# A change to a kernel

A Trainium2 kernel in raw Bass. Each change is traced through the code before it is run; then its result is given, and at the end why.

## The inputs

From the reference program:

~~~python
D_MODEL = 1024
BATCH = 1
SEQ = 256
DEPTH = 2
HEAD_DIM = 64
MIX_WIDTH = D_MODEL
DIFF_WIDTH = MIX_WIDTH // 2
MOBA_WIDTH = MIX_WIDTH - DIFF_WIDTH
DIFF_HEADS = DIFF_WIDTH // (2 * HEAD_DIM)
DIFF_V_DIM = 2 * HEAD_DIM
MOBA_HEADS = MOBA_WIDTH // HEAD_DIM
PROJ_WIDTH = 3 * DIFF_WIDTH + 3 * MOBA_WIDTH
N_BIAS_HEADS = DIFF_HEADS + MOBA_HEADS
D_FF = ((8 * D_MODEL // 3 + 127) // 128) * 128
CONV_WIDTH = 3
DIFF_Q_BLOCK = 128
MOBA_BLOCK = 256
MOBA_TOPK = 3
MOBA_Q_CHUNK = 64
REL_BUCKETS = 32
REL_MAX_EXACT = REL_BUCKETS // 2
REL_MAX_DISTANCE = 1024
NORM_EPS = 1e-6
GRID_W = 64
CTX_LEN = 256
MIX_WIDTH_2 = D_MODEL
A_HEADS = MIX_WIDTH_2 // (2 * HEAD_DIM)
A_WIDTH = A_HEADS * HEAD_DIM
DECAY_LORA = 64
ICLR_LORA = 64
GATE_LORA = 128
B_HEADS = MIX_WIDTH_2 // (2 * HEAD_DIM)
B_KV_HEADS = 2
WINDOW = 128
BLOCK = 128
C_HEADS = MIX_WIDTH_2 // (2 * HEAD_DIM)
NA_KH = 8
NA_KW = 16
NA_QC = 16
NA_KC = 32
D_HEADS = MIX_WIDTH_2 // (2 * HEAD_DIM)
D_KV_HEADS = 2
def setup_inputs(seed=0):
    out = dict(first_inputs(seed))
    for name, value in second_inputs(seed + 1).items():
        if name != "x":
            out[name + "_2"] = value
    return out
def setup_inputs(seed=0):
    import zlib
    import numpy as np
    out = dict(_drawn_inputs(seed))
    spreads = {}
    factors = {'ln_attn_g': 3.881,
     'qk_norm_g': 5.699,
     'diff_subln_g': 6.801,
     'ln_ffn_g': 4.736,
     'conv_b': 4.69,
     'g_post_mix_2': 13.652,
     'g_pre_ff_2': 11.17,
     'g_post_ff_2': 16.459,
     'a_w2_2': 22.273,
     'a_a0_2': 6.065,
     'a_gn_w_2': 24.531,
     'a_gn_b_2': 56.944,
     'b_sink_2': 45.798,
     'c_rpb_2': 10.391,
     'd_q_gain_2': 8.0,
     'd_k_gain_2': 8.0,
     'a_k_k_2': 2.757,
     'a_r_k_2': 4.145}
    for name, (base, spread) in spreads.items():
        noise = np.random.default_rng([zlib.crc32(name.encode()), seed]).standard_normal(out[name].shape)
        drawn = base * np.exp(spread * noise) if base else spread * noise
        out[name] = __import__('jax').numpy.asarray(drawn.astype(out[name].dtype))
    for name, factor in factors.items():
        out[name] = (out[name] * factor).astype(out[name].dtype)
    return out
~~~

## The kernel

This version passes the check below. Parts that the changes do not touch are left out, as marked.

~~~python
import math
from contextlib import ExitStack
import numpy as np
import concourse.bass as bass
from concourse import mybir
F32 = mybir.dt.float32
U8 = mybir.dt.uint8
R32 = mybir.dt.float32r
ALU = mybir.AluOpType
ACT = mybir.ActivationFunctionType
AX_X = mybir.AxisListType.X
P = 128
D = 1024
KT = D // P
SEQ = 256
TT = SEQ // P
DEPTH = 2
# ... lines 18 to 20 left out
D_FF = 2816
FT = D_FF // P
# ... lines 23 to 27 left out
A_IN = 1920
AT = A_IN // P
EPS = 1e-6
# ... lines 31 to 35 left out
NCH = 2 * SEQ // CH
# ... lines 37 to 39 left out
HIGH = 3
SLOT = 4 * 512
GRID_W, NA_KH, NA_KW = 64, 8, 16
# ... lines 43 to 103 left out
def first_and_second_block(nc, I, consts, out):
    with ExitStack() as ctx:
# ... lines 106 to 108 left out
        def sem(name):
            if name not in made:
                made[name] = ctx.enter_context(nc.semaphore(name))
            return made[name]
# ... lines 113 to 117 left out
        mod = sb("mod", [P, DEPTH, 6 * KT, 2])
# ... lines 119 to 131 left out
        half = sb("half", [P, 4 * NCH])
# ... lines 133 to 139 left out
        ident, head_ones, flip64, ones = const("ident"), const("head_ones"), const("flip64"), const("ones")
        stat_at = [0]
        def stats(n):
            at = stat_at[0]
            stat_at[0] += n
            assert stat_at[0] <= 1460
            return stat[:, at:at + n]
        class Region:
            def __init__(self, at=0, slots=0):
                self.at, self.end = at, n_arena + slots * SLOT
            def take(self, *shape):
                n = int(np.prod(shape))
                v = arena[:, self.at:self.at + n]
                self.at += n
                assert self.at <= self.end, self.at
                if len(shape) == 2:
                    v = v.rearrange("p (a b) -> p a b", a=shape[0])
                elif len(shape) == 3:
                    v = v.rearrange("p (a b c) -> p a b c", a=shape[0], b=shape[1])
                elif len(shape) == 4:
                    v = v.rearrange("p (a b c d) -> p a b c d", a=shape[0], b=shape[1], c=shape[2])
                return v
# ... lines 162 to 173 left out
        acc_at, tr_at, sc_at = {}, {}, {}
        fills = [0, 0, 0]
        def stage(key, acc=0, tr=0, sc=0):
# ... lines 177 to 180 left out
        acc_full, tr_full, sc_full = sem("acc_full"), sem("tr_full"), sem("sc_full")
# ... lines 182 to 184 left out
        POOLS = {"acc": (banks, acc_full, acc_drained), "tr": (trs, tr_full, tr_drained), "sc": (scs, sc_full, sc_drained)}
        def bank(pool, f):
            return POOLS[pool][0][f % len(POOLS[pool][0])]
        def claim(pe, pool, f):
            b, _, drained = POOLS[pool]
            if f >= len(b):
                pe.wait_ge(drained[f % len(b)], f // len(b))
            return b[f % len(b)]
        def filled(eng, pool, f):
            b, full, _ = POOLS[pool]
            eng.wait_ge(full, f + 1)
            return b[f % len(b)]
        def drain(pool, f):
            _, _, drained = POOLS[pool]
            return drained[f % len(drained)]
        def wait_drained(eng, pool, f):
            _, _, drained = POOLS[pool]
            eng.wait_ge(drained[f % len(drained)], f // len(drained) + 1)
        chunks = []
        release = []
        chunk_at = {}
# ... lines 206 to 208 left out
        def r32(v):
            row = arena.shape[1]
            p0, at = v.offset // row, v.offset % row
            last = at + sum(step * (n - 1) for step, n in list(v.ap)[1:])
            i = max(n for n, a in enumerate(edges) if a <= at)
            assert last < edges[i + 1], (at, last)
            width = edges[i + 1] - edges[i]
            return bass.AP(tensor=windows[i][:, :].tensor, offset=p0 * width + at - edges[i], ap=[[width, v.ap[0][1]]] + list(v.ap)[1:])
# ... lines 217 to 229 left out
        def plan_feat(key, w, cols, fills_of):
            chunk_at[key] = len(chunks)
            view = w.rearrange("(k p) n -> p k n", p=P)
            for (c0, c1), f in zip(cols, fills_of):
                chunks.append(view[:, :, c0:c1])
                release.append((acc_full, f))
# ... lines 236 to 280 left out
        def ahead_act(act, g):
            g = min(g, chunk_at["out2_0"] - 1) if held[0] else g
            while splits["high"] < len(split_chunks) and split_chunks[splits["high"]] <= g:
                n = splits["high"]
                c = split_chunks[n]
                wait_landed(act, c)
                if n >= HIGH:
                    act.wait_ge(*release[split_chunks[n - HIGH]])
                act.activation(r32(high_slot(c)[:, 0:size(c)]), raw_slot(c)[:, 0:size(c)], ACT.Copy).then_inc(high_made, 1)
                splits["high"] += 1
# ... lines 291 to 299 left out
        def parts(pe, g):
            pe.wait_ge(split_made, split_no[g] + 1)
            return shaped(high_slot(g), g), shaped(raw_slot(g), g)
        def both(pair, cut):
            return tuple(r32(cut(x)) for x in pair)
        def mm3(pe, ps, a, b, first, last):
            (ah, al), (bh, bl) = a, b
            pe.matmul(ps, ah, bh, start=first, stop=False)
            pe.matmul(ps, ah, bl, start=False, stop=False)
            return pe.matmul(ps, al, bh, start=False, stop=last)
# ... lines 310 to 313 left out
        norm_n = {}
# ... lines 315 to 317 left out
        def pairs(ncols):
            return [(c, min(c + 256, ncols)) for c in range(0, ncols, 256)]
# ... lines 320 to 362 left out
        EIGHTHS, ET = 8, FT2 // 8
# ... lines 364 to 375 left out
        plan_norm(("mix", 1, 1))
        plan_norm(("mix", 1, 0))
# ... lines 378 to 385 stand in the diff
        stage("attD", acc=16, tr=16, sc=8)
# ... lines 387 to 399 left out
        xn = r1.take(TT, D)
        at1 = r1.at
        hT = r1.take(KT, SEQ), r1.take(KT, SEQ)
        yT1 = hT
        at_gate = r1.at
# ... lines 405 to 409 left out
        prob = r1.take(2, 2, 512)
# ... lines 411 to 417 stand in the diff
        r0 = Region(at_att)
# ... lines 419 to 425 left out
        hankel = r0.take(N_BIAS, SEQ)
# ... lines 427 to 530 stand in the diff
                    if ready:
                        ready(k0 + kn)
                    for n, tt in enumerate(tts):
                        ps = claim(pe, "acc", f + n) if k0 == 0 else bank("acc", f + n)
                        for k in range(kn):
                            ins = mm3(pe, ps[:, 0:width], lhsT(k0 + k, tt), both(w, lambda v: v[:, k, :]),
                                      k0 + k == 0, k0 + k == kts - 1)
                        if k0 + kn == kts:
                            ins.then_inc(acc_full, 1)
                    if k0 + kn < kts:
                        ins.then_inc(chunk_read, 1)
                    g += 1
                f += len(tts)
        def tok_walk(eng, ahead, key, kts, blocks, evacuate=None, last=True):
            g = chunk_at[key]
            for b in range(blocks):
                n = -(-kts // 4)
                for i in range(n - 1):
                    ahead(eng, g + i + HIGH)
                if evacuate:
                    evacuate(b)
# ... lines 552 to 559 stand in the diff
                for kt in range(KT):
                    x = rhs(kt)
                    ins = mm3(pe, ps[:, 0:x[0].shape[1]], both(w, lambda v: v[:, kt, (i % 2) * P:(i % 2 + 1) * P]), x,
                              kt == 0, kt == KT - 1)
                ins.then_inc(acc_full, 1)
# ... lines 565 to 804 left out
            dve.tensor_copy(pcol[:, 0, :], filled(dve, "tr", f)[:, 0:P]).then_inc(drain("tr", f), 1)
# ... lines 806 to 808 left out
                dve.tensor_copy(pcol[:, groups[0]:groups[-1] + 1, :], filled(dve, "tr", f)[:, 0:n * P].rearrange("p (a b) -> p a b", a=n))\
# ... lines 810 to 828 left out
            dve.tensor_scalar(neg_sink[:, :], bcast[:, 2:10], -1.0, None, ALU.mult).then_inc(drain("acc", acc_at["bcast"]), 1)
            f = acc_at["t5"]
            dve.tensor_copy(t5_vec[0:N_BIAS, :], filled(dve, "acc", f)[0:N_BIAS, 0:384]).then_inc(drain("acc", f), 1)
        def t5_dve(dve):
            dve.wait_ge(keep_landed, 16)
            dve.tensor_copy(pairs8[:, :, :].rearrange("p a b -> p (a b)"), const("pairs")).then_inc(pairs8_set, 1)
# ... lines 835 to 878 left out
        def ada_gains(dve, att, l):
            wait_drained(dve, "tr", att.ada_tr[att.ada.index(N_ADA * (l + 1) - 1)])
            for w, (pre, post) in enumerate([("g_pre_mix_2", "g_post_mix_2"), ("g_pre_ff_2", "g_post_ff_2")]):
                scale, gate = mod[:, l, (3 * w + 1) * KT:(3 * w + 2) * KT, :], mod[:, l, (3 * w + 2) * KT:(3 * w + 3) * KT, :]
# ... lines 883 to 886 left out
        QK = {0: 0, 1: 1, 3: 2, 4: 3}
        PREV = {1: 0, 2: 1, 4: 3, 5: 4}
# ... lines 889 to 910 stand in the diff
                        wait_drained(pe, "acc", acc_at[("qkv", l)] + 2 * PREV[cb] + tt)
# ... lines 912 to 915 left out
                        ins.then_inc(tr_full, 1)
# ... lines 917 to 1030 left out
        def yT1_act(act, l):
            act.wait_ge(sub_gain_set, 1)
            for g in range(4):
                ps = filled(act, "tr", tr_at[("yT1", l)] + g)
                dst = yT1[0][:, 2 * g:2 * g + 2, :].rearrange("p a b -> p (a b)")
                act.activation(r32(dst), ps[:, :], ACT.Identity, scale=yT1_gain(l, g)).then_inc(yT1_high, 1)
        def yT1_dve(dve, l):
            dve.wait_ge(sub_gain_set, 1)
            for g in range(4):
                f = tr_at[("yT1", l)] + g
                ps = filled(dve, "tr", f)
                hi, lo = (v[:, 2 * g:2 * g + 2, :].rearrange("p a b -> p (a b)") for v in yT1)
                dve.wait_ge(yT1_high, 4 * l + g + 1)
                dve.scalar_tensor_tensor(r32(lo), ps[:, :], yT1_gain(l, g), r32(hi), ALU.mult, ALU.subtract).then_inc(drain("tr", f), 1)
        def out1_pe(pe, l):
            for g in (2, 3):
# ... lines 1047 to 1070 stand in the diff
        def conv_col(l, j, i, s):
            return col("conv_w", (l * CONV + j) * 2 * FT + s * FT + i)
        def up1_act(act, l):
            for i in range(FT + 2):
                n = FT * l + i
                if i < FT:
# ... lines 1077 to 1079 left out
                    for s in range(2):
                        act.activation(conv[:, i % 2, s, :], ps[:, s * SEQ:(s + 1) * SEQ], ACT.Identity,
                                       bias=col("conv_b", l * 2 * FT + s * FT + i), scale=conv_col(l, 2, i, s)).then_inc(conv_scaled, 1)
# ... lines 1083 to 1103 left out
        def up1_pool(pool, l):
            for i in range(FT + 2):
                n = FT * l + i
                if i < FT:
                    pool.wait_ge(act_done, n + 1)
                    pool.tensor_tensor(gT[1][:, i, :], act_g[:, i % 2, :], conv[:, i % 2, 1, :], ALU.mult).then_inc(g_full, 1)
                if i >= 2:
                    pool.wait_ge(g_high, n - 1)
# ... lines 1112 to 1119 stand in the diff
        yT = uT
# ... lines 1121 to 1200 left out
        def mod_mul(l, w, s):
            return lambda kt: mod_gain[:, l, w, kt, s:s + 1]
# ... lines 1203 to 1211 stand in the diff
                f = acc_at["projA"] + i
                act.activation(pA[:, i, :], filled(act, "acc", f)[:, :], ACT.Identity,
                               scale=shift_mid[:, i:i + 1]).then_inc(shift_scaled, 1)
                if i % 2 == 1 or i == AT - 1:
                    ahead_act(act, chunk_at["projA"] + i // 2 + HIGH)
            for i, func in ((12, ACT.Tanh), (14, ACT.Sigmoid)):
                wait_drained(act, "acc", acc_at["projA"] + i)
# ... lines 1219 to 1262 left out
        def dup_heads(ps, n=2):
# ... lines 1264 to 1329 left out
                dve.tensor_tensor(r32(lo), ps[:, :].rearrange("p (a b) -> p a b", a=4), r32(hi), ALU.subtract).then_inc(drain("tr", f), 1)
# ... lines 1331 to 1342 left out
            dve.tensor_scalar(kk_ss[:, :], filled(dve, "acc", f)[:, 0:32], 1e-24, None, ALU.max).then_inc(drain("acc", f), 1)
# ... lines 1344 to 1352 left out
                dve.tensor_tensor(kk[:, j, :], kk[:, j, :], ps[:, :], ALU.mult).then_inc(drain("tr", f), 1)
# ... lines 1354 to 1710 left out
                dve.tensor_tensor(lc[0][:, j, :], filled(dve, "acc", f)[:, :], vf[:, j, :], ALU.mult).then_inc(drain("acc", f), 1)
# ... lines 1712 to 1714 left out
                dve.tensor_tensor(a, a, filled(dve, "acc", f + 1)[:, :], ALU.mult).then_inc(drain("acc", f + 1), 1)
# ... lines 1716 to 1802 left out
                        dve.tensor_tensor(self.o[:, t, cols], bank("acc", f)[:, :], self.gate_of(t)[:, cols], ALU.mult).then_inc(drain("acc", f), 1)
# ... lines 1804 to 1863 left out
        def hidden_dve(dve, key, n0, n, place):
            for i in range(n + 1):
                if i < n:
                    lo = place(i)[1]
                    wait_drained(dve, "acc", acc_at[key] + i)
                    dve.tensor_tensor(lo, lo, lo, ALU.mult).then_inc(hid_squared, 1)
                if i:
                    hi, lo = place(i - 1)
                    dve.wait_ge(hid_high, n0 + i)
                    dve.tensor_tensor(r32(lo), lo, r32(hi), ALU.subtract).then_inc(hid_ready, 1)
                if i < n and i % 2:
                    ahead_dve(dve, chunk_at[key] + i // 2 + HIGH)
# ... lines 1876 to 1885 stand in the diff
                else:
                    pe.wait_ge(hid_ready, e * ET)
# ... lines 1888 to 1899 left out
        def ff0_vector(dve, post):
# ... lines 1901 to 1906 left out
            post.vector_rounds(dve, ("ff2", EIGHTHS - 1))
# ... lines 1908 to 1914 stand in the diff
                     lambda n: pe.wait_ge(hid_ready, FT2 + n))
# ... lines 1916 to 1925 left out
        ckT = r5.take(4, S2)
# ... lines 1927 to 1959 left out
        def near_pe(pe):
            pe.wait_ge(near_landed, 16 * 32)
            for i in range(8):
                ps = claim(pe, "acc", acc_at["near"] + i)
                pe.matmul(ps[:, :], flip64, hankels[i // 4][:, 2 * (i % 4):2 * (i % 4) + 2, :].rearrange("p a b -> p (a b)"),
                          start=True, stop=True).then_inc(acc_full, 1)
        def near_used(eng):
            eng.wait_ge(acc_full, acc_at["near"] + 4)
        def near_dve(dve, banks):
            for i in banks:
                f = acc_at["near"] + i
# ... lines 1971 to 1986 stand in the diff
                ps = claim(pe, "tr", tr_at["proj1"] + n)
                for j in range(nh // 2):
                    ins = pe.transpose(ps[:, j * P:(j + 1) * P], x[:, j * P:(j + 1) * P], ident)
# ... lines 1990 to 2002 stand in the diff
            def d_units(units):
# ... lines 2004 to 2017 left out
            for n, (x, f, nh, c, lat) in enumerate(D_UNITS):
# ... lines 2019 to 2022 left out
                else:
                    t = tr_at["proj1"] + n
                    act.activation(dqT[:, :, n * P:(n + 1) * P], filled(act, "tr", t)[:, :].rearrange("p (a b) -> p a b", a=4),
                                   ACT.Copy, scale=SCALE).then_inc(drain("tr", t), 1)
        def proj1_pool(pool):
            for n, (x, f, nh, c, lat) in enumerate(D_UNITS):
                pool.wait_ge(d_mean, n + 1)
# ... lines 2030 to 2036 stand in the diff
# ... lines 2037 to 2088 left out
                dve.tensor_tensor(r32(lo), ps[:, :], r32(hi), ALU.subtract).then_inc(drain("tr", f), 1)
# ... lines 2090 to 2097 left out
        ff1 = Post("ff1", 1, 1, (0,), o_ff1, gate_ff, diag_ff, None, after_norm(("ff", 1, 0)), "ff2_1", FT2)
        def ctx_ready(eng, tt=TT - 1):
            eng.wait_ge(ctx_landed, 16)
        def mod_norms(l, w):
            out = []
            for s in ((1, 0) if (l, w) != (1, 1) else (0,)):
                if (l, w) == (0, 0):
                    ready = ctx_ready if s else stream_ready(DEPTH, "attn")
                else:
                    post = {(0, 1): mix0, (1, 0): ff0, (1, 1): mix1}[l, w]
                    ready = lambda eng, tt=TT - 1, post=post, s=s: post.updated(eng, s, tt)
                dst = uT1 if (l, w) == (1, 1) else tuple(v[:, :, SEQ:] if s == 0 else v[:, :, 0:SEQ] for v in uT)
                out.append((("ff" if w else "mix", l, s), h_ctx if s else h_lat, ready, mod_mul(l, w, s), mod_shift(l, w, s), dst))
            return out
        out_stored = sem("out_stored")
        def stream_ready(l, which):
            def ready(eng, tt=TT - 1):
                if l == 0 and which == "attn":
                    eng.wait_ge(x_landed, 16)
                    return
                f = acc_at[("out1", l)] if which == "ffn" else acc_at[("down1", l - 1)]
                for i in range(3 + tt):
                    wait_drained(eng, "acc", f + i)
            return ready
# ... lines 2122 to 2133 stand in the diff
        @block.sync
        def _(sp):
# ... lines 2136 to 2151 left out
        def _(pool):
# ... lines 2153 to 2179 left out
            ff1.pool_gate(pool)
# ... lines 2181 to 2190 stand in the diff
                    norm_scalar(act, ("qkv", l), first_norm(l, "attn"))
# ... lines 2192 to 2194 left out
                ahead_act(act, chunk_at[("out1", l)] + HIGH - 1)
# ... lines 2196 to 2203 stand in the diff
            att_bc.scalar(act)
            yTB_act(act)
            act.dma_start(lora[:, 0, :], I["a_w2_2"][0].rearrange("d l c -> (d l) c")).then_inc(lora_landed, 16)
            act.dma_start(lora[:, 1, :], I["a_a2_2"][0].rearrange("d l c -> (d l) c")).then_inc(lora_landed, 16)
# ... lines 2208 to 2230 left out
        @block.tensor
# ... lines 2232 to 2238 stand in the diff
                if l == 0:
                    t5_pe(pe)
                    later_params_pe(pe)
# ... lines 2242 to 2252 stand in the diff
            att_bl.tensor(pe)
# ... lines 2254 to 2261 left out
            pe.wait_ge(yA_low, 4)
# ... lines 2263 to 2274 stand in the diff
                wait_drained(pe, "tr", tr_at["proj1"] + n)
# ... lines 2276 to 2279 left out
            yT2_pe(pe, (att_c, att_d))
# ... lines 2281 to 2295 stand in the diff
                ahead_dve(dve, chunk_at[("qkv", l)] + HIGH - 1)
# ... lines 2297 to 2302 left out
                    ada_gains(dve, att[("att1", l)], 0)
# ... lines 2304 to 2316 stand in the diff
            att_bl.vector(dve)
# ... lines 2318 to 2326 left out
            scan_over(dve)
# ... lines 2328 to 2348 stand in the diff
_INS = ["x", "ln_attn_g", "w_in", "qk_norm_g", "diff_lambda", "diff_subln_g", "w_out", "ln_ffn_g", "w_up", "conv_w",
# ... lines 2350 to 2370 left out
~~~

## The check

Each version is built for the chip and then run in the instruction-level simulator with its race detector on. The run must end, and the outputs must be finite and agree with the reference within bounds. A version can fail by a data race, a semaphore race, a deadlock, NaN or inf, wrong values, a read of memory that it has not written, or a refusal by the build. The simulator fills memory that was never written with NaN and refuses most reads of bytes that still belong to an earlier tile.

## Change 1, to the kernel above

~~~diff
--- before.py
+++ after.py
@@ -378,8 +378,8 @@
         stage("near", acc=8)
         stage("proj1", acc=4 + 4 + 4 + 2 + 4, tr=6)
         f = acc_at["proj1"]
-        plan_feat("proj1", I["w_in_odd_2"][0][:, 0:1024], pairs(1024), [f + 2, f + 4, f + 6, f + 8])
-        chunk_at["proj1_k"] = chunk_at["proj1"] + 2
+        plan_feat("proj1_k", I["w_in_odd_2"][0][:, 512:1024], pairs(512), [f + 2, f + 4])
+        plan_feat("proj1", I["w_in_odd_2"][0][:, 0:512], pairs(512), [f + 6, f + 8])
         plan_tok("proj1_tok", I["w_in_odd_2"][0][:, 1024:2304], KT, f + 8, [ALL, LATS, ALL])
         stage("gate_mix1", acc=2)
         stage("attC", acc=16, tr=16, sc=8)
@@ -411,7 +411,7 @@
         probT = r1.take(2, 1024)
         y1 = r1.take(TT, D)
         mod_row = r1.take(512)
-        r1b = Region(at_gate)
+        r1b = Region(at1 + 2 * KT * 2 * SEQ)
         gT = r1b.take(FT, SEQ), r1b.take(FT, SEQ)
         conv = r1b.take(2, 2, SEQ)
         act_g = r1b.take(2, SEQ)
@@ -427,104 +427,107 @@
         def first_const(name):
             at, n = FIRST_AT[name]
             return first[:, at:at + n]
-        norm_ss = norm_ms = norm_rs = stats(2 * 16)
-        norm_summed, norm_mean, norm_rstd, norm_xn = (
-            sem("norm_summed"), sem("norm_mean"), sem("norm_rstd"), sem("norm_xn"))
-        norm_high_set, norm_done = sem("norm_high_set"), sem("norm_done")
-        norm_highs = [0]
+        norm_ms = norm_rs = stats(2 * 16)
+        norm_summed, norm_rstd, norm_xn = sem("norm_summed"), sem("norm_rstd"), sem("norm_xn")
+        norm_high_set, mod_norm_done = sem("norm_high_set"), sem("mod_norm_done")
         dve_chain = sem("dve_chain")
         chain = [0]
         def link(dve, ins):
             chain[0] += 1
             ins.then_inc(dve_chain, 1)
             dve.wait_ge(dve_chain, chain[0])
-        def norm_act(act, key, src, ready, gain, shift, dst):
-            n = norm_n[key]
+        def norm_tile(key, tt):
+            return 2 * norm_n[key] + tt
+        def norm_fill(key, tt, half):
+            return tr_at[("norm", key)] + 2 * tt + half
+        def norm_square(act, norm, tt):
+            key, src, ready, gain, shift, dst = norm
+            n = norm_tile(key, tt)
+            ready(act, tt)
+            act.activation(dst[0][:, 4 * tt:4 * tt + 4, :], src[:, tt, :].rearrange("p (a b) -> p a b", b=SEQ), ACT.Square,
+                           scale=D ** -0.5, accum_out=norm_ms[:, n:n + 1]).then_inc(norm_summed, 1)
+        def norm_pool(pool, key):
             for tt in range(TT):
-                ready(act, tt)
-                act.activation(dst[0][:, 4 * tt:4 * tt + 4, :], src[:, tt, :].rearrange("p (a b) -> p a b", b=SEQ), ACT.Square,
-                               accum_out=norm_ss[:, 2 * n + tt:2 * n + tt + 1]).then_inc(norm_summed, 1)
-        def norm_pool(pool, key):
-            n = norm_n[key]
-            pool.wait_ge(norm_mean, n + 1)
-            pool.tensor_tensor(norm_rs[:, 2 * n:2 * n + 2], norm_ms[:, 2 * n:2 * n + 2], half[:, 0:2],
-                               ALU.pow).then_inc(norm_rstd, 1)
-        def norm_high(act, key, src, ready, gain, shift, dst):
-            for g in range(4):
-                f = tr_at[("norm", key)] + g
-                if shift and g % 2 == 0:
+                n = norm_tile(key, tt)
+                pool.wait_ge(norm_summed, n + 1)
+                pool.tensor_scalar(norm_rs[:, n:n + 1], norm_ms[:, n:n + 1], EPS, -0.5, ALU.add, ALU.pow).then_inc(norm_rstd, 1)
+        def norm_scale(dve, norm, tt):
+            key, src, ready, gain, shift, dst = norm
+            n = norm_tile(key, tt)
+            ready(dve, tt)
+            if norm_n[key]:
+                before = [k for k in norm_n if norm_n[k] == norm_n[key] - 1][0]
+                dve.wait_ge(tr_full, norm_fill(before, tt, 1) + 1)
+            dve.wait_ge(norm_rstd, n + 1)
+            dve.tensor_scalar(xn[:, tt, :], src[:, tt, :], norm_rs[:, n:n + 1], None, ALU.mult).then_inc(norm_xn, 1)
+        def norm_turn(pe, key, tt):
+            pe.wait_ge(norm_xn, norm_tile(key, tt) + 1)
+            for half in range(2):
+                ps = claim(pe, "tr", norm_fill(key, tt, half))
+                for k in range(4):
+                    kt = 4 * half + k
+                    ins = pe.transpose(ps[:, k * P:(k + 1) * P], xn[:, tt, kt * P:(kt + 1) * P], ident)
+                ins.then_inc(tr_full, 1)
+        def norm_quarter(norm, tt, half):
+            key, src, ready, gain, shift, dst = norm
+            hi, lo = (v[:, 4 * half:4 * half + 4, tt * P:(tt + 1) * P] for v in dst)
+            cols = [(4 * half + k, slice(k * P, (k + 1) * P)) for k in range(4)]
+            return norm_fill(key, tt, half), hi, lo, cols
+        def norm_high(act, norm, tt):
+            key, src, ready, gain, shift, dst = norm
+            if shift:
+                f, hi, lo, cols = norm_quarter(norm, tt, 1)
+                ps = filled(act, "tr", f)
+                for k, (kt, c) in enumerate(cols):
+                    ins = act.activation(lo[:, k, :], ps[:, c], ACT.Identity, bias=shift(kt), scale=gain(kt))
+                ins.then_inc(drain("tr", f), 1)
+            for half in range(2):
+                f, hi, lo, cols = norm_quarter(norm, tt, half)
+                if shift:
                     wait_drained(act, "tr", f)
+                    ins = act.activation(r32(hi), lo, ACT.Copy)
                 else:
                     ps = filled(act, "tr", f)
-                for i in range(2):
-                    kt = 2 * g + i
-                    hi, lo = r32(dst[0][:, kt, :]), dst[1][:, kt, :]
-                    if shift and g % 2 == 0:
-                        ins = act.activation(hi, lo, ACT.Copy)
-                    elif shift:
-                        x = ps[:, i * SEQ:(i + 1) * SEQ]
-                        act.activation(lo, x, ACT.Identity, bias=shift(kt), scale=gain(kt))
-                        ins = act.activation(hi, x, ACT.Identity, bias=shift(kt), scale=gain(kt))
-                    else:
-                        ins = act.activation(hi, ps[:, i * SEQ:(i + 1) * SEQ], ACT.Identity, scale=gain(kt))
-                ins.then_inc(norm_high_set if not shift or g % 2 == 0 else drain("tr", f), 1)
-        def norm_dve(dve, key, src, ready, gain, shift, dst):
-            n = norm_n[key]
-            dve.wait_ge(norm_summed, 2 * n + 2)
-            dve.tensor_scalar(norm_ms[:, 2 * n:2 * n + 2], norm_ss[:, 2 * n:2 * n + 2], 1.0 / D, EPS,
-                              ALU.mult, ALU.add).then_inc(norm_mean, 1)
-            ready(dve)
-            if n:
-                dve.wait_ge(tr_full, tr_at[("norm", [k for k in norm_n if norm_n[k] == n - 1][0])] + 4)
-            dve.wait_ge(norm_rstd, n + 1)
-            for tt in range(TT):
-                dve.tensor_scalar(xn[:, tt, :], src[:, tt, :], norm_rs[:, 2 * n + tt:2 * n + tt + 1], None,
-                                  ALU.mult).then_inc(norm_xn, 1)
-            for g in range(5 if shift else 4):
-                f = tr_at[("norm", key)] + g
-                if shift and g in (0, 2):
-                    ps = filled(dve, "tr", f)
-                    for i in range(2):
-                        kt = 2 * g + i
-                        ins = dve.tensor_scalar(dst[1][:, kt, :], ps[:, i * SEQ:(i + 1) * SEQ], gain(kt), shift(kt), ALU.mult, ALU.add)
-                    ins.then_inc(drain("tr", f), 1)
-                if shift and g:
-                    if g % 2:
-                        norm_highs[0] += 1
-                        dve.wait_ge(norm_high_set, norm_highs[0])
-                    else:
-                        wait_drained(dve, "tr", f - 1)
-                    for i in range(2):
-                        hi, lo = (v[:, 2 * g - 2 + i, :] for v in dst)
-                        ins = dve.tensor_tensor(r32(lo), lo, r32(hi), ALU.subtract)
-                    ins.then_inc(norm_done, 1)
-                if not shift:
-                    norm_highs[0] += 1
-                    dve.wait_ge(norm_high_set, norm_highs[0])
-                    for i in range(2):
-                        kt = 2 * g + i
-                        hi, lo = (v[:, kt, :] for v in dst)
-                        dve.scalar_tensor_tensor(r32(lo), bank("tr", f)[:, i * SEQ:(i + 1) * SEQ], gain(kt), r32(hi), ALU.mult, ALU.subtract)\
-                           .then_inc(drain("tr", f) if i else norm_done, 1)
-        def norm_pe(pe, key):
-            n = norm_n[key]
-            for g in range(4):
-                f = tr_at[("norm", key)] + g
-                ps = claim(pe, "tr", f)
-                for i in range(2):
-                    for tt in range(TT):
-                        if g == 0 and i == 0:
-                            pe.wait_ge(norm_xn, 2 * n + tt + 1)
-                        kt = 2 * g + i
-                        ins = pe.transpose(ps[:, i * SEQ + tt * P:i * SEQ + (tt + 1) * P],
-                                           xn[:, tt, kt * P:(kt + 1) * P], ident)
-                ins.then_inc(tr_full, 1)
-        def norm_wait(pe, key):
-            pe.wait_ge(norm_done, 4 * norm_n[key] + 4)
-            wait_drained(pe, "tr", tr_at[("norm", key)] + 3)
-        def tok_gemm(pe, key, f, kts, blocks, lhsT, ready=None):
+                    for k, (kt, c) in enumerate(cols):
+                        ins = act.activation(r32(hi[:, k, :]), ps[:, c], ACT.Identity, scale=gain(kt))
+                ins.then_inc(norm_high_set, 1)
+        def norm_low(dve, norm, tt, half):
+            key, src, ready, gain, shift, dst = norm
+            f, hi, lo, cols = norm_quarter(norm, tt, half)
+            if shift and half == 0:
+                ps = filled(dve, "tr", f)
+                for k, (kt, c) in enumerate(cols):
+                    ins = dve.tensor_scalar(lo[:, k, :], ps[:, c], gain(kt), shift(kt), ALU.mult, ALU.add)
+                ins.then_inc(drain("tr", f), 1)
+            dve.wait_ge(norm_high_set, 2 * norm_tile(key, tt) + half + 1)
+            if shift:
+                wait_drained(dve, "tr", f)
+                dve.tensor_tensor(r32(lo), lo, r32(hi), ALU.subtract).then_inc(mod_norm_done, 1)
+            else:
+                for k, (kt, c) in enumerate(cols):
+                    ins = dve.scalar_tensor_tensor(r32(lo[:, k, :]), bank("tr", f)[:, c], gain(kt), r32(hi[:, k, :]), ALU.mult, ALU.subtract)
+                ins.then_inc(drain("tr", f), 1)
+        def norm_dve(dve, *norms):
+            for norm in norms:
+                norm_scale(dve, norm, 0)
+                if not norm[4]:
+                    norm_low(dve, norm, 0, 0)
+                norm_scale(dve, norm, 1)
+                for tt in range(TT):
+                    for half in range(2):
+                        if norm[4] or tt or half:
+                            norm_low(dve, norm, tt, half)
+        def norm_ready(pe, key, tt, half):
+            if key[0] in ("mix", "ff"):
+                first_mod = min(n for k, n in norm_n.items() if k[0] in ("mix", "ff"))
+                pe.wait_ge(mod_norm_done, 4 * (norm_n[key] - first_mod) + 2 * tt + half + 1)
+            else:
+                wait_drained(pe, "tr", norm_fill(key, tt, half))
+        def tok_gemm(pe, key, f, kts, blocks, lhsT, ready=None, before=None):
             g = chunk_at[key]
-            for tts in blocks:
+            for b, tts in enumerate(blocks):
+                if before:
+                    before(b)
                 for k0 in range(0, kts, 4):
                     w = parts(pe, g)
                     kn, width = chunks[g].shape[1], chunks[g].shape[2]
@@ -552,8 +555,23 @@
                 if last or b + 1 < blocks:
                     ahead(eng, g + n - 1 + HIGH)
                 g += n
-        def feat_gemm(pe, key, f, n, rhs):
-            for i in range(n):
+        def feat_gemm_by_stream(pe, key, f, n, norm, turns):
+            for s, cols in ((1, slice(0, SEQ)), (0, slice(SEQ, 2 * SEQ))):
+                for i in range(n):
+                    if s and i in turns:
+                        norm_turn(pe, norm(0), turns[i])
+                    w = parts(pe, chunk_at[key] + i // 2)
+                    ps = claim(pe, "acc", f + i) if s else bank("acc", f + i)
+                    for kt in range(KT):
+                        if i == 0 and kt % 4 == 0:
+                            for tt in range(TT):
+                                norm_ready(pe, norm(s), tt, kt // 4)
+                        ins = mm3(pe, ps[:, cols], both(w, lambda v: v[:, kt, (i % 2) * P:(i % 2 + 1) * P]),
+                                  both(uT, lambda v: v[:, kt, cols]), kt == 0, kt == KT - 1)
+                    if not s:
+                        ins.then_inc(acc_full, 1)
+        def feat_gemm(pe, key, f, n, rhs, start=0):
+            for i in range(start, n):
                 if i % 2 == 0:
                     w = parts(pe, chunk_at[key] + i // 2)
                 ps = claim(pe, "acc", f + i)
@@ -889,22 +907,29 @@
         qk_squared, qk_mean, qk_rstd = sem("qk_squared"), sem("qk_mean"), sem("qk_rstd")
         qk_ss = qk_ms = qk_rs = stats(8 * 8)
         def qkv_pe(pe, l):
-            norm_wait(pe, ("attn", l))
+            norm = ("attn", l)
             g = chunk_at[("qkv", l)]
             for cb in range(6):
                 f = acc_at[("qkv", l)] + 2 * cb
-                for k0 in (0, 4):
-                    w = parts(pe, g)
-                    g += 1
-                    for tt in range(TT):
-                        ps = claim(pe, "acc", f + tt) if k0 == 0 else bank("acc", f + tt)
-                        for k in range(4):
-                            x = both(hT, lambda v: v[:, k0 + k, tt * P:(tt + 1) * P])
-                            ins = mm3(pe, ps[:, :], x, both(w, lambda v: v[:, k, :]), k0 + k == 0, k0 + k == KT - 1)
-                        if k0:
-                            ins.then_inc(acc_full, 1)
-                    if k0 == 0:
+                if cb == 0:
+                    order = [(k0, tt) for tt in range(TT) for k0 in (0, 4)]
+                else:
+                    order = [(k0, tt) for k0 in (0, 4) for tt in range(TT)]
+                for n, (k0, tt) in enumerate(order):
+                    if cb == 0:
+                        norm_ready(pe, norm, tt, k0 // 4)
+                    w = parts(pe, g + k0 // 4)
+                    ps = claim(pe, "acc", f + tt) if k0 == 0 else bank("acc", f + tt)
+                    for k in range(4):
+                        x = both(hT, lambda v: v[:, k0 + k, tt * P:(tt + 1) * P])
+                        ins = mm3(pe, ps[:, :], x, both(w, lambda v: v[:, k, :]), k0 + k == 0, k0 + k == KT - 1)
+                    if k0:
+                        ins.then_inc(acc_full, 1)
+                    elif tt == TT - 1:
                         ins.then_inc(chunk_read, 1)
+                    if cb == 0 and n == 0:
+                        norm_turn(pe, norm, 1)
+                g += 2
                 if cb in PREV:
                     for tt in range(TT):
                         u = 2 * QK[PREV[cb]] + tt
@@ -1047,24 +1072,28 @@
                 wait_drained(pe, "tr", tr_at[("yT1", l)] + g)
             tok_gemm(pe, ("out1", l), acc_at[("out1", l)], KT, [LAT] * 2,
                      lambda kt, tt: both(yT1, lambda v: v[:, kt, tt * P:(tt + 1) * P]))
-        def add_dve(dve, key, kts):
+        def add_dve(dve, key, kts, after=None):
             def add(hf):
                 for tt in range(TT):
                     f = acc_at[key] + 2 * hf + tt
                     ps = filled(dve, "acc", f)
                     x = h_lat[:, tt, hf * 512:(hf + 1) * 512]
                     dve.tensor_tensor(x, x, ps[:, :], ALU.add).then_inc(drain("acc", f), 1)
+                if after:
+                    after(hf)
             tok_walk(dve, ahead_dve, key, kts, 2, add, last=False)
         conv_scaled, act_done, g_full, g_high, g_done = (
             sem("conv_scaled"), sem("act_done"), sem("g_full"), sem("g_high"), sem("g_done"))
         def up1_pe(pe, l):
-            norm_wait(pe, ("ffn", l))
             for i in range(FT):
                 w = parts(pe, chunk_at[("up1", l)] + i)
                 f = acc_at[("up1", l)] + i
                 ps = claim(pe, "acc", f)
                 for s in range(2):
                     for kt in range(KT):
+                        if i == 0 and s == 0 and kt % 4 == 0:
+                            for tt in range(TT):
+                                norm_ready(pe, ("ffn", l), tt, kt // 4)
                         ins = mm3(pe, ps[:, s * SEQ:(s + 1) * SEQ], both(w, lambda v: v[:, kt, s, :]), both(hT, lambda v: v[:, kt, :]),
                                   kt == 0, kt == KT - 1)
                 ins.then_inc(acc_full, 1)
@@ -1112,8 +1141,13 @@
                     lo = gT[1][:, i - 2, :]
                     pool.tensor_tensor(r32(lo), lo, r32(gT[0][:, i - 2, :]), ALU.subtract).then_inc(g_done, 1)
         def down1_pe(pe, l):
+            def turn_context(block):
+                if l == DEPTH - 1 and block == 1:
+                    for tt in range(TT):
+                        norm_turn(pe, ("mix", 0, 1), tt)
             tok_gemm(pe, ("down1", l), acc_at[("down1", l)], FT, [LAT] * 2,
-                     lambda kt, tt: both(gT, lambda v: v[:, kt, tt * P:(tt + 1) * P]), lambda n: pe.wait_ge(g_done, FT * l + n))
+                     lambda kt, tt: both(gT, lambda v: v[:, kt, tt * P:(tt + 1) * P]), lambda n: pe.wait_ge(g_done, FT * l + n),
+                     turn_context)
         S2 = 2 * SEQ
         r2 = Region(at1)
         uT = r2.take(KT, S2), r2.take(KT, S2)
@@ -1203,9 +1237,8 @@
         shift_mid = stats(AT)
         shift_mid_set, shift_scaled, lora_in = sem("shift_mid_set"), sem("shift_scaled"), sem("lora_in")
         def projA_pe(pe):
-            for s in (1, 0):
-                norm_wait(pe, ("mix", 0, s))
-            feat_gemm(pe, "projA", acc_at["projA"], AT, lambda kt: both(uT, lambda v: v[:, kt, :]))
+            feat_gemm_by_stream(pe, "projA", acc_at["projA"], 4, lambda s: ("mix", 0, s), {1: 0, 2: 1})
+            feat_gemm(pe, "projA", acc_at["projA"], AT, lambda kt: both(uT, lambda v: v[:, kt, :]), 4)
         def projA_act(act):
             act.wait_ge(shift_mid_set, 1)
             for i in range(AT):
@@ -1876,10 +1909,12 @@
         def eighth(e):
             return ("ff1", e), e * ET, ET, lambda i: tuple(v[:, e % 2, i, :] for v in hid)
         def ff0_tensor(pe, post):
-            for s in (1, 0):
-                norm_wait(pe, ("ff", 0, s))
+            for tt in range(TT):
+                norm_turn(pe, ("ff", 0, 1), tt)
             for e in range(EIGHTHS + 1):
-                if e < EIGHTHS:
+                if e == 0:
+                    feat_gemm_by_stream(pe, ("ff1", 0), acc_at[("ff1", 0)], ET, lambda s: ("ff", 0, s), {2: 0, 3: 1})
+                elif e < EIGHTHS:
                     feat_gemm(pe, ("ff1", e), acc_at[("ff1", e)], ET, lambda kt: both(uT, lambda v: v[:, kt, :]))
                 if e == 0:
                     post.tensor_gate(pe)
@@ -1908,7 +1943,11 @@
             near_dve(dve, range(4, 8))
         ff1_tiles = ("ff1_1", FT2, FT2, lambda i: tuple(v[:, i, :] for v in hid1))
         def ff1_tensor(pe, post):
-            norm_wait(pe, ("ff", 1, 0))
+            for tt in range(TT):
+                norm_turn(pe, ("ff", 1, 0), tt)
+            for half in range(2):
+                for tt in range(TT):
+                    norm_ready(pe, ("ff", 1, 0), tt, half)
             feat_gemm(pe, "ff1_1", acc_at["ff1_1"], FT2, lambda kt: both(uT1, lambda v: v[:, kt, :]))
             post.tensor_gate(pe)
             tok_gemm(pe, "ff2_1", post.f0, FT2, [LAT] * 2, lambda kt, tt: both(hid1, lambda v: v[:, kt, tt * P:(tt + 1) * P]),
@@ -1971,16 +2010,16 @@
                 win = const("near")[:, (i // 4) * SEQ:(i // 4 + 1) * SEQ].unsqueeze(1).broadcast_to([P, 2, SEQ])
                 dve.tensor_tensor(near[:, i // 4, 2 * (i % 4):2 * (i % 4) + 2, :],
                                   filled(dve, "acc", f)[:, :].rearrange("p (a b) -> p a b", a=2), win, ALU.add).then_inc(drain("acc", f), 1)
-        PQ, PK, PV, PDQ, PDK = (lambda: [acc_at["proj1"] + n for n in (0, 4, 8, 12, 14)])()
+        PK, PQ, PV, PDQ, PDK = (lambda: [acc_at["proj1"] + n for n in (0, 4, 8, 12, 14)])()
         d_mean, d_rstd, d_normed, gains_landed = sem("d_mean"), sem("d_rstd"), sem("d_normed"), sem("gains_landed")
         d_ss, d_ms, d_rs = stats(48), stats(48), stats(48)
         D_UNITS = [(dk_tok[:, tt, :], PDK + tt, 4, 16 + 4 * tt, tt - 2 if tt >= 2 else None) for tt in ALL]
         D_UNITS = [(dq_tok[:, tt, :], PDQ + tt, 8, 8 * tt, tt) for tt in range(TT)] + D_UNITS
         def proj1_pe(pe):
-            for s in (1, 0):
-                norm_wait(pe, ("mix", 1, s))
+            for tt in range(TT):
+                norm_turn(pe, ("mix", 1, 1), tt)
+            feat_gemm_by_stream(pe, "proj1_k", PK, 4, lambda s: ("mix", 1, s), {2: 0, 3: 1})
             feat_gemm(pe, "proj1", PQ, 4, lambda kt: both(uT, lambda v: v[:, kt, SEQ:S2]))
-            feat_gemm(pe, "proj1_k", PK, 4, lambda kt: both(uT, lambda v: v[:, kt, :]))
             tok_gemm(pe, "proj1_tok", PV, KT, [ALL, LATS, ALL], lambda kt, tt: both(uT, lambda v: v[:, kt, tt * P:(tt + 1) * P]))
             for n, (x, f, nh, c, lat) in enumerate(D_UNITS):
                 pe.wait_ge(d_normed, n + 1)
@@ -1990,13 +2029,13 @@
                 ins.then_inc(tr_full, 1)
         def proj1_act(act):
             for i in range(4):
+                act.activation(ckT[:, i, :], filled(act, "acc", PK + i)[:, :], ACT.Copy).then_inc(drain("acc", PK + i), 1)
+                if i % 2:
+                    ahead_act(act, chunk_at["proj1_k"] + i // 2 + HIGH)
+            for i in range(4):
                 act.activation(cqT[:, i, :], filled(act, "acc", PQ + i)[:, 0:SEQ], ACT.Copy, scale=SCALE).then_inc(drain("acc", PQ + i), 1)
                 if i % 2:
                     ahead_act(act, chunk_at["proj1"] + i // 2 + HIGH)
-            for i in range(4):
-                act.activation(ckT[:, i, :], filled(act, "acc", PK + i)[:, :], ACT.Copy).then_inc(drain("acc", PK + i), 1)
-                if i % 2:
-                    ahead_act(act, chunk_at["proj1_k"] + i // 2 + HIGH)
             def c_values():
                 for tt in ALL:
                     act.activation(cv_tok[:, tt, :], filled(act, "acc", PV + tt)[:, :], ACT.Copy).then_inc(drain("acc", PV + tt), 1)
@@ -2030,7 +2069,7 @@
                 pool.tensor_tensor(d_rs[:, c:c + nh], d_ms[:, c:c + nh], half[:, 0:nh], ALU.pow).then_inc(d_rstd, 1)
         def proj1_dve(dve):
             dve.wait_ge(gains_landed, 32)
-            for key in ("proj1", "proj1_k"):
+            for key in ("proj1_k", "proj1"):
                 for i in range(2):
                     wait_drained(dve, "acc", (PQ if key == "proj1" else PK) + 2 * i + 1)
                     ahead_dve(dve, chunk_at[key] + i + HIGH)
@@ -2122,12 +2161,18 @@
         def mix_lhs(y):
             return lambda kt, tt: both(y, lambda v: v[:, kt, tt * P:(tt + 1) * P])
         block = ctx.enter_context(nc.Block())
+        def norm_squares(act, *norms):
+            for norm in norms:
+                for tt in range(TT):
+                    norm_square(act, norm, tt)
+        def norm_highs(act, *norms):
+            for norm in norms:
+                for tt in range(TT):
+                    norm_high(act, norm, tt)
         def norm_scalar(act, following, *norms):
-            for norm in norms:
-                norm_act(act, *norm)
+            norm_squares(act, *norms)
+            norm_highs(act, *norms)
             ahead_act(act, chunk_at[following] + HIGH - 1)
-            for norm in norms:
-                norm_high(act, *norm)
         def first_norm(l, which):
             gain = lambda kt: col("ln_attn_g" if which == "attn" else "ln_ffn_g", KT * l + kt)
             return (which, l), h_lat, stream_ready(l, which), gain, None, hT
@@ -2181,10 +2226,10 @@
             ff1.pool_rstd(pool)
         @block.scalar
         def _(act):
-            norm_act(act, *first_norm(0, "attn"))
+            norm_squares(act, first_norm(0, "attn"))
             ahead_act(act, 0)
             setup_bias_act(act)
-            norm_high(act, *first_norm(0, "attn"))
+            norm_highs(act, first_norm(0, "attn"))
             ahead_act(act, HIGH - 1)
             for l in range(DEPTH):
                 if l:
@@ -2196,8 +2241,12 @@
                 tok_walk(act, ahead_act, ("out1", l), KT, 2, last=False)
                 norm_scalar(act, ("up1", l), first_norm(l, "ffn"))
                 up1_act(act, l)
-                tok_walk(act, ahead_act, ("down1", l), FT, 2, last=False)
-            norm_scalar(act, "projA", *mod_norms(0, 0))
+                if l < DEPTH - 1:
+                    tok_walk(act, ahead_act, ("down1", l), FT, 2, last=False)
+            mix_ctx, mix_lat = mod_norms(0, 0)
+            norm_squares(act, mix_ctx)
+            tok_walk(act, ahead_act, ("down1", DEPTH - 1), FT, 2, lambda b: norm_highs(act, mix_ctx) if b == 0 else None, last=False)
+            norm_scalar(act, "projA", mix_lat)
             projA_act(act)
             projB_act(act)
             att_bl.scalar(act)
@@ -2232,7 +2281,7 @@
         def _(pe):
             setup_pe(pe)
             for l in range(DEPTH):
-                norm_pe(pe, ("attn", l))
+                norm_turn(pe, ("attn", l), 0)
                 if l == 0:
                     setup_bias_pe(pe)
                 qkv_pe(pe, l)
@@ -2242,11 +2291,10 @@
                 att[("att1", l)].tensor(pe)
                 yT1_pe(pe, l, att[("att1", l)])
                 out1_pe(pe, l)
-                norm_pe(pe, ("ffn", l))
+                for tt in range(TT):
+                    norm_turn(pe, ("ffn", l), tt)
                 up1_pe(pe, l)
                 down1_pe(pe, l)
-            for key, *_ in mod_norms(0, 0):
-                norm_pe(pe, key)
             projA_pe(pe)
             projB_pe(pe)
             projB_wait(pe)
@@ -2263,12 +2311,8 @@
             for tt in (2, 3):
                 wait_drained(pe, "tr", tr_at["yTB"] + tt)
             tok_gemm(pe, "out2_0", mix0.f0, KT, [ALL] * 2, mix_lhs(yT))
-            for key, *_ in mod_norms(0, 1):
-                norm_pe(pe, key)
             ff0_tensor(pe, ff0)
             near_pe(pe)
-            for key, *_ in mod_norms(1, 0):
-                norm_pe(pe, key)
             proj1_pe(pe)
             mix1.tensor_gate(pe)
             for n in (4, 5):
@@ -2281,15 +2325,13 @@
             for g in (2, 3):
                 wait_drained(pe, "tr", tr_at["yT1_2"] + g)
             tok_gemm(pe, "out2_1", mix1.f0, KT, [LAT] * 2, mix_lhs(yT2))
-            for key, *_ in mod_norms(1, 1):
-                norm_pe(pe, key)
             ff1_tensor(pe, ff1)
         @block.vector
         def _(dve):
             lambda_dve(dve)
             setup_dve(dve)
             for l in range(DEPTH):
-                norm_dve(dve, *first_norm(l, "attn"))
+                norm_dve(dve, first_norm(l, "attn"))
                 if l == 0:
                     ahead_dve(dve, 0)
                     setup_bias_dve(dve)
@@ -2304,13 +2346,22 @@
                 yT1_dve(dve, l)
                 ahead_dve(dve, chunk_at[("out1", l)] + HIGH - 1)
                 add_dve(dve, ("out1", l), KT)
-                norm_dve(dve, *first_norm(l, "ffn"))
+                norm_dve(dve, first_norm(l, "ffn"))
                 ahead_dve(dve, chunk_at[("up1", l)] + HIGH - 1)
                 up1_dve(dve, l)
-                add_dve(dve, ("down1", l), FT)
+                if l < DEPTH - 1:
+                    add_dve(dve, ("down1", l), FT)
             dve.wait_ge(mod_ready, 2)
-            for norm in mod_norms(0, 0):
-                norm_dve(dve, *norm)
+            mix_ctx, mix_lat = mod_norms(0, 0)
+            for tt in range(TT):
+                norm_scale(dve, mix_ctx, tt)
+            def context_lows(hf):
+                if hf == 0:
+                    for tt in range(TT):
+                        for half in range(2):
+                            norm_low(dve, mix_ctx, tt, half)
+            add_dve(dve, ("down1", DEPTH - 1), FT, context_lows)
+            norm_dve(dve, mix_lat)
             ahead_dve(dve, chunk_at["projA"] + HIGH - 1)
             projA_dve(dve)
             projB_dve(dve)
@@ -2328,21 +2379,18 @@
             held[1] = False
             rwkv_out_dve(dve)
             mix0.vector(dve)
-            for norm in mod_norms(0, 1):
-                norm_dve(dve, *norm)
+            norm_dve(dve, *mod_norms(0, 1))
             ahead_dve(dve, chunk_at[("ff1", 0)] + HIGH - 1)
             ff0_vector(dve, ff0)
             near_used(dve)
-            for norm in mod_norms(1, 0):
-                norm_dve(dve, *norm)
+            norm_dve(dve, *mod_norms(1, 0))
             ahead_dve(dve, chunk_at["proj1"] + HIGH - 1)
             proj1_dve(dve)
             att_c.vector(dve)
             att_d.vector(dve)
             yT2_dve(dve)
             mix1.vector(dve)
-            for norm in mod_norms(1, 1):
-                norm_dve(dve, *norm)
+            norm_dve(dve, *mod_norms(1, 1))
             ahead_dve(dve, chunk_at["ff1_1"] + HIGH - 1)
             hidden_dve(dve, *ff1_tiles)
             ff1.vector(dve)
~~~

### Trace

1. Hunks in the diff's order.
- Plan: "proj1" splits into "proj1_k" (columns 512:1024, fills f+2, f+4) and "proj1" (columns 0:512, fills f+6, f+8).
- `r1b` moves gT, conv and act_g from `at_gate` to `at1 + 2 * KT * 2 * SEQ`.
- Norm helpers are rewritten per token tile: `norm_square`, `norm_scale`, `norm_turn`, `norm_high`, `norm_low`, `norm_ready`. They use norm_summed, norm_rstd, norm_xn, norm_high_set and mod_norm_done, with four tr fills per norm.
- `tok_gemm` gains `before`; `feat_gemm_by_stream` is new; `feat_gemm` gains `start`.
- `qkv_pe`: column block 0 runs tile by tile, with `norm_turn(pe, norm, 1)` after its first quarter.
- `add_dve` gains `after`. up1, down1, projA, ff0, ff1 and proj1 take the new waits; PK and PQ swap.
- Scalar, tensor and vector programs are reordered to match.

2. Plan hunk. K columns now come first: PK = fills 0 to 3, PQ = 4 to 7. Chunk releases f+2, f+4, f+6, f+8 are the counts after two fills each. Scalar drains PK then PQ, and vector walks "proj1_k" then "proj1". `ahead_dve(dve, chunk_at["proj1"] + HIGH - 1)` before proj1 now names a chunk two further on. Does that block? That is proj1_k+4, whose high slot waits for the release of proj1_k+1, meaning acc_full at f+4. On vector this call comes after `norm_dve` has finished both norms. PE can then complete K fills 0 to 3 from proj1_k chunks 0 and 1 if those are already split. Whether scalar has split chunk 4 by then depends on its `ahead_act` calls: `norm_scalar`'s following key is in left-out text, but `proj1_act` reaches proj1_k+3 and +4 through its own calls after draining PK+1 and PK+3. Four claimed acc fills match what ALL already holds open in `tok_gemm`. No cycle shows here.

3. Region hunk. uT takes 2 x 8 x 512 = 8192 words from at1, and gT now begins at at1 + 8192. The early `norm_square` of mix_ctx therefore cannot touch gT while down1 reads it. It does overlap hT, but scalar reaches it only after `up1_act`, whose last fill wait covers the last up1 matmul. r1b ends at at1 + 8192 + 11264 + 1024 + 512 = at1 + 20992. n_arena and the r32 edges are left out, so no total can be formed.

4. Norm counts. `norm_high_set` rises twice per tile, and `2 * norm_tile + half + 1` gives 1, 2, 3, 4 for the first norm. `norm_xn` and `norm_summed` rise once per tile. For modulated norms, mod_norm_done rises four times, matching `4 * (...) + 2 * tt + half + 1`. Half 1 is drained by scalar and half 0 by vector, and both `norm_low` and `norm_high` wait on the drain. The counts close. On Pool, EPS add and pow -0.5 replace the mean step, with inputs scaled by D ** -0.5 before Square: the same value.

5. `feat_gemm_by_stream` with ff0. Stream 1 fills columns 0:256 of the claimed banks; stream 0 then starts columns 256:512 of those same banks. The Trainium skill's PSUM page says a starting matmul clears written-bits over the bank but leaves data intact. The first column group is already complete, so no accumulation is lost. acc_full rises only in the second pass.

Can scalar's late `ahead_act` in `norm_scalar` starve stream 1? For projA, the preceding `tok_walk(..., last=False)` reaches last down1 chunk + 2, which is projA+1. projA chunks 0 and 1 are covered before the lat highs. Closed for projA.

6. down1 of the last layer. n = ceil(22/4) = 6. Scalar and vector request splits through g+7 before block 0's callback, and PE needs only g to g+5 for block 0. PE then turns the context tiles, whose xn was written before `add_dve`. Vector and scalar drain the tr fills in the callback. No cycle follows from this order.

7. First norm of layer 0. Vector runs:
`norm_dve(dve, first_norm(l, "attn"))`
`if l == 0:` / `ahead_dve(dve, 0)` / `setup_bias_dve(dve)`.
Inside `norm_dve` with no shift: scale(0), low(0,0), scale(1), low(0,1), low(1,0), low(1,1). norm_n is 0, so tile 1 is n = 1. low(1,0) executes `dve.wait_ge(norm_high_set, 2 * norm_tile(key, tt) + half + 1)`, which is 3.

Who raises it to 3? Scalar's `norm_highs` for tt = 1, after `filled(act, "tr", f)` with f = norm_fill(key, 1, 0), the third fill of this norm. Who fills that? Only `norm_turn(pe, ("attn", 0), 1)`. PE's program is now `norm_turn(pe, ("attn", l), 0)`, `setup_bias_pe(pe)`, `qkv_pe(pe, l)`. The second turn stands inside qkv_pe under `if cb == 0 and n == 0`, after the first quarter's matmuls.

8. What does that quarter need? `norm_ready(pe, norm, 0, 0)` is met by vector's low(0,0). Next, `w = parts(pe, g + k0 // 4)` with g = chunk_at[("qkv", 0)] runs `pe.wait_ge(split_made, split_no[g] + 1)`. Scalar's `ahead_act(act, 0)` raises only high_made. The low part in raw_slot, which `parts` returns as the second operand, needs the other half of the split. `ahead_dve` is the matching vector walker, and its first printed call is `ahead_dve(dve, 0)`, below `norm_dve`. Its body is left out, as is `setup_dve`.

Could an earlier call supply chunk 0? Layer 1 has one through the down1 walk of `add_dve`; layer 0 has no preceding walk. The printed index 0 after the norm is what a first split looks like. On these lines vector waits at norm_high_set >= 3, scalar waits for the third tr fill, PE waits for split_made, and split_made waits for vector's next statement.

9. Is the same ring closed earlier, at `setup_bias_pe`? It precedes qkv_pe on PE, while `setup_bias_dve` stands after `norm_dve`. If its claims outrun the acc banks and vector owns a drain, PE stops there instead. Its body is left out; either stop has the same form. In the old order, `norm_pe` turned all four fills before setup_bias_pe and qkv_pe, so vector could finish the norm before it split any weight chunk. That independence is removed.

10. Weighing. Steps 3 to 6 show no wrong count. Unseen edges and arena size leave a small chance of a build refusal. The first fault met in execution is the layer 0 ring of steps 7 and 8, independent of timing. It fails to close only if left-out setup code already splits chunk 0 and needs no later vector work. The forecast is a hang at the start of the kernel.

Verdict before the run: it deadlocks (chance of passing: 14 in 100).

### Result

The version was refused by the build.

~~~text
AssertionError: tensor_scalar on nc.gpsimd: op0=add and op1=pow must each be one of bypass, add, subtract, mult, max, min, is_equal, is_gt, is_ge, is_le, is_lt, the Pool engine's TENSOR_SCALAR op set (neuron-cc: NCC_IXCG966 "Instruction engine check failed (Pool)"; a bit-vector op pair is a Vector-engine-only form there, NCC_IBIR766). not_equal and the bit-vector ops run on nc.vector.tensor_scalar; divide, pow, mod and abs_max on neither engine's tensor_scalar
  line 2416, in kernel: first_and_second_block(nc, dram, consts, out[0])
  line 2196, in first_and_second_block: @block.gpsimd
  line 2200, in _: norm_pool(pool, ("attn", l))
  line 453, in norm_pool: pool.tensor_scalar(norm_rs[:, n:n + 1], norm_ms[:, n:n + 1], EPS, -0.5, ALU.add, ALU.pow).then_inc(norm_rstd, 1)
~~~

## Trying a fix

The build refuses `pool.tensor_scalar(..., EPS, -0.5, ALU.add, ALU.pow)` at line 453, reached from line 2200: pow is outside Pool's TENSOR_SCALAR set. The change set it off by folding two instructions into this one; step 4 of the trace checked only its value. The repair can add EPS, then use Pool's `tensor_tensor` pow with `half`. The add returns to vector, as before, so `norm_mean` again orders Pool's read of `half` after any vector setup. No other printed Pool line has the slip. Separately, steps 7 and 8 describe a likely ring at layer 0: vector waits for turn 1, which stands behind weights that vector likely splits only after the norm. Both turns therefore go before `setup_bias_pe` at layer 0; layer 1 keeps the new order.

~~~diff
--- before.py
+++ after.py
@@ -429,5 +429,6 @@
             return first[:, at:at + n]
         norm_ms = norm_rs = stats(2 * 16)
-        norm_summed, norm_rstd, norm_xn = sem("norm_summed"), sem("norm_rstd"), sem("norm_xn")
+        norm_summed, norm_mean, norm_rstd, norm_xn = (
+            sem("norm_summed"), sem("norm_mean"), sem("norm_rstd"), sem("norm_xn"))
         norm_high_set, mod_norm_done = sem("norm_high_set"), sem("mod_norm_done")
         dve_chain = sem("dve_chain")
@@ -450,9 +451,12 @@
             for tt in range(TT):
                 n = norm_tile(key, tt)
-                pool.wait_ge(norm_summed, n + 1)
-                pool.tensor_scalar(norm_rs[:, n:n + 1], norm_ms[:, n:n + 1], EPS, -0.5, ALU.add, ALU.pow).then_inc(norm_rstd, 1)
+                pool.wait_ge(norm_mean, norm_n[key] + 1)
+                pool.tensor_tensor(norm_rs[:, n:n + 1], norm_ms[:, n:n + 1], half[:, 0:1], ALU.pow).then_inc(norm_rstd, 1)
         def norm_scale(dve, norm, tt):
             key, src, ready, gain, shift, dst = norm
             n = norm_tile(key, tt)
+            if tt == 0:
+                dve.wait_ge(norm_summed, n + 2)
+                dve.tensor_scalar(norm_ms[:, n:n + 2], norm_ms[:, n:n + 2], EPS, None, ALU.add).then_inc(norm_mean, 1)
             ready(dve, tt)
             if norm_n[key]:
@@ -928,5 +932,5 @@
                     elif tt == TT - 1:
                         ins.then_inc(chunk_read, 1)
-                    if cb == 0 and n == 0:
+                    if l and cb == 0 and n == 0:
                         norm_turn(pe, norm, 1)
                 g += 2
@@ -2284,4 +2288,5 @@
                 norm_turn(pe, ("attn", l), 0)
                 if l == 0:
+                    norm_turn(pe, ("attn", l), 1)
                     setup_bias_pe(pe)
                 qkv_pe(pe, l)
~~~

Pool keeps only a pow form that the version before the change already used. `norm_mean` rises once per norm and `norm_rstd` once per tile, so the counts close; vector waits for both squares, which need nothing from that vector norm. Turning both tiles first at layer 0 restores the former independence from vector's split. The added semaphore is one the old kernel had. Risks are faults the refusal hid: arena edges after the move of `r1b`, and rings in the streamed products. Chance of passing: 60 in 100.

The patched version passed the check.

The patched version passed the check, and it was not run on a chip. The patch cures the refusal. `dve.wait_ge(norm_summed, n + 2)` makes tile 0's scaling wait for tile 1's square, and layer 0 gives up turning tile 1 after the first quarter. That second move, and ordering `half` after vector setup, guess at left-out lines.

## Why change 1 failed

The rule comes from the message: both ops of a Pool `tensor_scalar` must be in its TENSOR_SCALAR set. Here `add` is in the set and `pow` is not. The message adds that `pow` is in neither engine's `tensor_scalar`, so moving the same line to vector would not help. What protected these lines before the change was the form: the power went through `pool.tensor_tensor(..., half[:, 0:2], ALU.pow)`, which builds in the kernel that passes, and vector added EPS beforehand.

On a chip. The build refuses this version, so no program exists and nothing reaches a chip.

The trace in hindsight. Step 4 is where the fault was passed over: "On Pool, EPS add and pow -0.5 replace the mean step ... the same value." The value is indeed the same, but the step assumed that the op pair is legal in that instruction on that engine. The printed diff showed a warning: the removed code kept `pow` in `tensor_tensor` with a `half` tile, on the same engine, where a scalar exponent would have been simpler.

The ring that steps 7 and 8 infer, partly from left-out lines, would lie behind the refusal and was not run. The patched version moves `norm_turn(pe, ("attn", l), 1)` before `setup_bias_pe(pe)` at layer 0, so its pass neither proves nor disproves that ring. Step 10 and the verdict, which name that ring as the first fault met and forecast a hang, were wrong in any case, because the build stopped first. Step 10 looked for a build refusal only in the edges and the arena size.

To carry over. When a change fuses a Pool step into `tensor_scalar`, check each op against the set that this instruction accepts on Pool. A `pow` that builds there as `tensor_tensor` is no evidence for the `tensor_scalar` form, on Pool or on vector.
